# Hybrid network: attention with recurrence, product-key experts, state-space mixing, dilated attention

A Trainium2 kernel in Tile, and a series of changes to it. Each change is traced through the code, then its result is given.

The kernel runs `mixers`, `peer`, `ssd` and `dilated` in turn on one activation tile `x` of 16 × 256 columns. `parts` streams weights through the `w` tag by DMA and splits each block into `wh` and `wl` on ScalarE and VectorE; TensorE multiplies `wh` by the high and low activation halves and `wl` by the high half into PSUM, with up to three parts made ahead. Generators in `self.side`, advanced by `tick`, interleave attention and normalization work with the projections. Each `ada_step` forms one modulation column in `self.mod` from `self.cb`; `self.rate` sets how many steps each weight unit brings, and `ada_until` issues those still missing. Semaphores generated from the tile accesses order the engines, and a tile keeps its slot until its last access.

## The inputs

The reference program's inputs, by name, type and shape:

~~~text
x: float32 [1, 256, 2048]
g_mix: float32 [1, 2048]
w_in: float32 [1, 2048, 3584]
sink: float32 [1, 16]
conv_w: float32 [1, 4, 1024]
conv_b: float32 [1, 1024]
fwd_wa: float32 [1, 16, 64, 64]
fwd_ba: float32 [1, 1024]
fwd_wx: float32 [1, 16, 64, 64]
fwd_bx: float32 [1, 1024]
fwd_lam: float32 [1, 1024]
bwd_wa: float32 [1, 16, 64, 64]
bwd_ba: float32 [1, 1024]
bwd_wx: float32 [1, 16, 64, 64]
bwd_bx: float32 [1, 1024]
bwd_lam: float32 [1, 1024]
g_attn_out: float32 [1, 1024]
g_lru_out: float32 [1, 1024]
w_out: float32 [1, 2048, 2048]
g_ffn: float32 [1, 2048]
w_pq: float32 [1, 2048, 2048]
sub_k1: float32 [1, 8, 128, 128]
sub_k2: float32 [1, 8, 128, 128]
u_emb: float32 [1, 16384, 2048]
v_emb: float32 [1, 16384, 2048]
g_final: float32 [2048]
c_2: float32 [1, 2048]
ada_w_2: float32 [2, 2048, 6144]
ada_b_2: float32 [2, 6144]
ln_g_2: float32 [2, 2048]
ln_b_2: float32 [2, 2048]
a_in_w_2: float32 [1, 2048, 10304]
a_conv_w_2: float32 [1, 4, 6144]
a_conv_b_2: float32 [1, 6144]
a_dt_bias_2: float32 [1, 64]
a_A_log_2: float32 [1, 64]
a_D_2: float32 [1, 64]
a_norm_g_2: float32 [1, 4096]
a_out_w_2: float32 [1, 4096, 2048]
kv_w_2: float32 [2048, 6144]
b_in_w_2: float32 [1, 2048, 4096]
b_out_w_2: float32 [1, 1024, 2048]
~~~

## The kernel

This version passes the check below. Parts that the changes do not touch are left out, as marked.

~~~python
from collections import deque
from contextlib import ExitStack
from itertools import chain
import numpy as np
import concourse.bass as bass
import concourse.tile as tile
from concourse import mybir
F32 = mybir.dt.float32
F32R = mybir.dt.float32r
U32 = mybir.dt.uint32
BF16 = mybir.dt.bfloat16
AF = mybir.ActivationFunctionType
ALU = mybir.AluOpType
AX = mybir.AxisListType
PSUM = bass.MemoryType.PSUM
DRAM = bass.MemoryType.DRAM
D = 2048
S = 256
KT = D // 128
ALPHA = 4.0 ** 0.25
BIG = 1e30
LRU_AT = [1, 4, 7, 9]
GELU_C = (2 / np.pi) ** 0.5
CH = 8
NC = 128 // CH
AHEAD = 3
LEAD = 6
RATE = 0.15, 0.32, 0.22, 0.5
LN_UNITS = {0: 1, 1: 1, 2: 2, 4: 4, 8: 4, 12: 2, 14: 2}
DIL = ((128, 1), (512, 4), (2048, 16))
Q_ORDER = [h for i in range(8) for h in ((i, 4 + i) if i < 4 else (4 + i, 8 + i))]
VEC = {}
NVEC = 0
for _n, _c in (("g_mix", 16), ("conv_w", 32), ("conv_b", 8), ("bias", 32), ("lam", 16),
               ("g_attn", 8), ("g_lru", 8), ("g_ffn", 16), ("g_final", 16), ("sink", 16),
               ("ada_b", 96), ("ln_g", 32), ("ln_b", 32), ("a_conv_w", 192), ("a_conv_b", 48),
               ("a_D", 32), ("norm_g", 32), ("dt_bias", 1), ("A_log", 1)):
    VEC[_n] = (NVEC, NVEC + _c)
    NVEC += _c
def _cols(v):
    return np.asarray(v).reshape(-1, 128).T
def _wtiles(w):
    k, n = w.shape
    return np.ascontiguousarray(w.reshape(k // 128, 128, n // 128, 128).transpose(2, 1, 0, 3))
def _wrows(w, kc, nc):
    k, n = w.shape
    return np.ascontiguousarray(
        w.reshape(k // (128 * kc), kc, 128, n // nc, nc).transpose(3, 0, 2, 1, 4))
def _consts():
# ... lines 50 to 53 left out
    cos = np.tile(np.cos(ang.astype(np.float64)).astype(f).T, (4, 1))
    sin = np.tile(np.sin(ang.astype(np.float64)).astype(f).T, (4, 1))
# ... lines 56 to 72 left out
    c0 = np.concatenate([np.eye(128, dtype=f), np.ones((128, 128), f),
                         np.tile(np.arange(128, dtype=f), (128, 1))], 1)
    return (np.ascontiguousarray(c0, f), np.ascontiguousarray(c1, f), np.ascontiguousarray(c2, f))
def prepare(i):
# ... lines 77 to 109 left out
    def put(n, m):
        lo, hi = VEC[n]
        v[:m.shape[0], lo:hi] = m
    put("g_mix", _cols(i["g_mix"][0]))
    put("conv_w", _cols(i["conv_w"][0]))
# ... lines 115 to 121 left out
    put("sink", np.tile(i["sink"][0][Q_ORDER], (128, 1)))
    put("ada_b", _cols(i["ada_b_2"]))
    put("ln_g", _cols(i["ln_g_2"]))
    put("ln_b", _cols(i["ln_b_2"]))
# ... lines 126 to 130 left out
    put("A_log", i["a_A_log_2"][0][:, None])
    a["vecs"] = v
    a["c0"], a["c1"], a["c2"] = _consts()
    return a
def after(c):
    lo, hi = max(LEAD, c + 4) * CH, min(c + 5, NC) * CH
    return range(lo, max(lo, hi))
def units(a):
    t16, t4 = [KT, 128], [4, 512]
    def three(*ws):
        for k in (0, 8):
            for w in ws:
                yield w[:, k:k + 8, :], [8, 128]
# ... lines 144 to 190 left out
class Route:
    def __init__(self, prog, pool, slots, b):
        self.prog, self.nc, self.rp, self.b, self.slots = prog, prog.nc, pool, b, slots
        self.v = pool.tile([128, 16, 16], F32, name=f"v{b}")
        self.ix = pool.tile([128, 16, 16], U32, name=f"ix{b}")
        self.s = pool.tile([128, 8, 16], F32, name=f"s{b}")
        self.pos = pool.tile([128, 8, 16], U32, name=f"pos{b}")
    def top16(self, v, ix, t):
        nc = self.nc
        nc.vector.max(v[:, 0:8], t)
        nc.vector.max_index(ix[:, 0:8], v[:, 0:8], t)
        nc.vector.match_replace(t, v[:, 0:8], t, -3e38)
        nc.vector.max(v[:, 8:16], t)
        nc.vector.max_index(ix[:, 8:16], v[:, 8:16], t)
    def keys(self, n, ps):
        t = self.rp.tile([128, 128], F32, name="sc", tag="sc", bufs=4)
        self.nc.scalar.activation(t, ps, AF.Copy)
        self.top16(self.v[:, n, :], self.ix[:, n, :], t)
    def pairs(self, h):
        cand = self.rp.tile([128, 16, 16], F32, name="cand", tag="cand", bufs=2)
        self.nc.vector.tensor_tensor(cand, self.v[:, 2 * h, :, None].to_broadcast([128, 16, 16]),
                                     self.v[:, 2 * h + 1, None, :].to_broadcast([128, 16, 16]), op=ALU.add)
        self.top16(self.s[:, h, :], self.pos[:, h, :], cand.rearrange("p i j -> p (i j)"))
    def finish(self, pp):
        nc, rp, s = self.nc, self.rp, self.s
        r = rp.tile([128, 3, 128], F32, name="r", tag="rr", bufs=2)
# ... lines 217 to 219 left out
        ixf = rp.tile([128, 16, 16], BF16, name="ixf", tag="rixf")
        nc.vector.tensor_copy(ixf, self.ix)
        pi = rp.tile([128, 8, 16], U32, name="pi", tag="rpi")
        pf = rp.tile([128, 8, 16], BF16, name="pf", tag="rpf")
        eq = rp.tile([128, 8, 16, 16], BF16, name="eq", tag="req", bufs=2)
        io16 = rp.tile([128, 16], BF16, name="io16", tag="io16")
# ... lines 226 to 228 left out
        for side in range(2):
# ... lines 230 to 235 left out
            pw = rp.tile([128, 128, 16], BF16, name="pw", tag="rpw")
# ... lines 237 to 243 left out
        den = rp.tile([128, 8], F32, name="den", tag="rden")
# ... lines 245 to 247 left out
        pt = pp.tile([128, 3, 128], F32, name="pt", tag="sm")
        for i in range(3):
            nc.tensor.transpose(pt[:, i, :], r[:, i, :], self.prog.ident)
        t = slice(self.b * 128, self.b * 128 + 128)
        nc.scalar.activation(self.slots[:, 0:3, t], pt, AF.Copy)
        nc.scalar.activation(self.slots[:, 3, t], pt[:, 1, :], AF.Copy, scale=-1.0)
class Prog:
    def __init__(self, ctx, tc, a, dbg=None):
# ... lines 256 to 258 left out
        cp = ctx.enter_context(tc.tile_pool(name="const", bufs=1))
        self.wp = ctx.enter_context(tc.tile_pool(name="wp", bufs=2))
        self.mm = ctx.enter_context(tc.tile_pool(name="mm", bufs=3, space=PSUM))
        self.xd = ctx.enter_context(tc.tile_pool(name="dd", bufs=1, space=DRAM)).tile([128, KT, S], F32, name="xd")
        self.vecs = cp.tile([128, NVEC], F32, name="vecs")
        g = VEC["g_mix"][1]
        nc.scalar.dma_start(self.vecs[:, 0:g], a["vecs"][:, 0:g])
        nc.scalar.dma_start(self.vecs[:, g:], a["vecs"][:, g:])
        c0 = self.c0 = cp.tile([128, 384], F32, name="c0")
        self.ident, self.ones, self.iota = c0[:, 0:128], c0[:, 128:256], c0[:, 256:384]
        self.ntmp = 8
        self.mod = cp.tile([128, 96], F32, name="mod")
        self.lnr = cp.tile([128, 2, S], F32, name="lnr")
        self.xs = cp.tile([128, KT, 512], F32R, name="xs")
        self.cb = None
        self.adas, self.rate, self.due = 0, 0.0, 0.0
        self.plan, self.made, self.side = self.parts(), deque(), []
        self.last = None
        self.eps = {}
        for e in (1e-6, 1e-5):
            t = cp.tile([128, 1], F32, name=f"eps{len(self.eps)}")
            nc.vector.memset(t, e)
            self.eps[e] = t
    def vec(self, n, k=None):
        lo, hi = VEC[n]
        return self.vecs[:, lo:hi] if k is None else self.vecs[:, lo + k:lo + k + 1]
    def tmp(self, pool, m=128):
        return pool.tile([128, S], F32, name="tmp", tag="tmp", bufs=self.ntmp)
    def parts(self):
        nc = self.nc
        for src, shape in units(self.a):
            w = self.wp.tile([128] + shape, F32, name="w", tag="w", bufs=3)
            nc.sync.dma_start(w, src)
            step = 1024 // shape[1]
            for k in range(0, shape[0], step):
                wh = self.wp.tile([128, step, shape[1]], F32R, name="wh", tag="wh", bufs=4)
                wl = self.wp.tile([128, step, shape[1]], F32R, name="wl", tag="wl", bufs=4)
                nc.scalar.activation(wh, w[:, k:k + step, :], AF.Copy)
                nc.vector.tensor_tensor(wl, w[:, k:k + step, :], wh.bitcast(F32), op=ALU.subtract)
                yield wh, wl
            self.due += self.rate
            while self.due >= 1:
                self.due -= 1
                self.ada_step()
    def part(self, shape, ahead=AHEAD):
        while len(self.made) <= ahead:
            p = next(self.plan, None)
            if p is None:
                break
            self.made.append(p)
        wh, wl = self.made.popleft()
        assert list(wh.shape) == [128] + shape, (wh.shape, shape)
        return wh, wl
    def tick(self):
        for g in list(self.side):
            if next(g, self) is self:
                self.side.remove(g)
    def drain(self):
        while self.side:
            self.tick()
    def split(self, dst, src):
        nc = self.nc
        nc.scalar.activation(dst[..., 0:S], src, AF.Copy)
        nc.vector.tensor_tensor(dst[..., S:2 * S], src, dst[..., 0:S].bitcast(F32), op=ALU.subtract)
    def mms(self, ps, xs, kt, first=True, last=True):
        nc = self.nc
        for j in range(0, kt, 8):
            wh, wl = self.part([8, 128])
            for k in range(8):
                nc.tensor.matmul(ps, wh[:, k, :], xs[:, j + k, :], start=first and j + k == 0, stop=False,
# ... lines 329 to 331 left out
    def gemm3(self, xs, each, start=False, between=lambda half, i: None):
        nc = self.nc
        pss = [self.mm.tile([128, 512], F32, name="mm", tag="mm") for _ in range(3)]
        def one(ps, w, j, k):
            nc.tensor.matmul(ps, w[0][:, k, :], xs[:, j + k, :], start=j + k == 0, stop=False, skip_group_check=True)
            nc.tensor.matmul(ps[:, 0:S], w[1][:, k, :], xs[:, j + k, 0:S], start=False, stop=j + k == KT - 1,
                             skip_group_check=True)
        for half in range(2):
            if half == 0 and not start:
                each(0)
                ws = [self.part([8, 128], 2 - i) for i in range(3)]
                for k in range(8):
                    for ps, w in zip(pss, ws):
                        one(ps, w, 0, k)
                continue
            for i, ps in enumerate(pss):
                if i == 0 and half == 1:
                    each(1)
                w = self.part([8, 128], AHEAD if half else 0)
                if i == 0 and half == 0:
                    self.begun = each(0)
# ... lines 353 to 356 left out
    def gemm(self, xs, kt=KT):
        ps = self.mm.tile([128, 512], F32, name="mm", tag="mm")
        self.mms(ps, xs, kt)
        return ps
    def evac(self, pool, out, ps, m=128, scale=None):
        nc = self.nc
        lo = self.tmp(pool)
        if scale is None:
            nc.scalar.activation(lo[:m], ps[:m, S:2 * S], AF.Copy)
            nc.vector.tensor_tensor(out, ps[:m, 0:S], lo[:m], op=ALU.add)
        else:
            nc.scalar.activation(lo[:m], ps[:m, S:2 * S], AF.Copy, scale=scale)
            nc.vector.scalar_tensor_tensor(out, ps[:m, 0:S], scale, lo[:m], op0=ALU.mult, op1=ALU.add)
    def queued(self, make):
        if self.last is None:
            i = make()
        else:
            with self.tc.issue_after(self.last):
                i = make()
        self.last, self.pinned = i.ins, i
    def act(self, *args, **kw):
        self.queued(lambda: self.nc.scalar.activation(*args, **kw))
    def ln_tables(self, pin=False):
        self.queued(lambda: self.nc.scalar.preload_act_table_set("natural_log_exp_and_others"))
        if pin:
            self.tc.keep_in_program_order(self.pinned)
    def rstd(self, pool, pp, tiles, n, eps):
        nc = self.nc
        ps = pp.tile([128, S], F32, name="ssum", tag="sm")
        for k, t in enumerate(tiles):
            sq = self.tmp(pool)
            nc.scalar.activation(sq, t, AF.Square)
            nc.tensor.matmul(ps, self.ones, sq, start=k == 0, stop=k == len(tiles) - 1)
        return self.inv(pool, ps, n, eps)
# ... lines 391 to 407 left out
    def square(self, pool, acc, t, first=False):
        if first:
            self.nc.scalar.activation(acc, t, AF.Square)
        else:
            sq = self.tmp(pool)
            self.nc.scalar.activation(sq, t, AF.Square)
            self.nc.vector.tensor_tensor(acc, acc, sq, op=ALU.add)
    def total(self, pp, *tiles):
        ps = pp.tile([128, S], F32, name="ssum", tag="sm")
        for i, t in enumerate(tiles):
            self.nc.tensor.matmul(ps, self.ones, t, start=i == 0, stop=i == len(tiles) - 1)
        return ps
    def norm_split(self, pool, xs, x, g, y, kt, k0=0):
        nc = self.nc
        for k in range(kt):
            t = self.tmp(pool)
            nc.vector.scalar_tensor_tensor(t, x[:, k, :], g[:, k:k + 1], y, op0=ALU.mult, op1=ALU.mult)
            self.split(xs[:, k0 + k, :], t)
    def log1p(self, pool, out, y, shape):
        nc = self.nc
        d = pool.tile(shape, F32, name="lpd", tag="lpd", bufs=1)
        s2 = pool.tile(shape, F32, name="lps", tag="lps", bufs=1)
# ... lines 430 to 438 left out
    def mixers(self, x):
        tc, nc, a = self.tc, self.nc, self.a
        with ExitStack() as st:
            cp = st.enter_context(tc.tile_pool(name="c1", bufs=1))
            tp = st.enter_context(tc.tile_pool(name="t1", bufs=2))
            pp = st.enter_context(tc.tile_pool(name="p1", bufs=4, space=PSUM))
            pq = st.enter_context(tc.tile_pool(name="q1", bufs=1, space=PSUM))
# ... lines 446 to 459 left out
            c1 = cp.tile([128, 1152], F32, name="c1")
            total = pq.tile([128, S], F32, name="po", tag="po")
            def squares(half, i):
                if i == 1:
                    for k in range(8 * half, 8 * half + 8):
                        t = self.tmp(tp)
                        nc.scalar.activation(t, x[:, k, :], AF.Square)
                        nc.tensor.matmul(total, self.ones, t, start=k == 0, stop=k == KT - 1)
# ... lines 468 to 470 left out
            rs = cp.tile([128, S], F32, name="rs")
            rst = cp.tile([128, 2], F32, name="rst")
            def scales():
                self.inv(tp, total, D, 1e-6, out=rs)
                nc.vector.tensor_tensor(cos, cos, rs, op=ALU.mult)
                nc.vector.tensor_tensor(sin, sin, rs, op=ALU.mult)
                pt = pp.tile([128, 2, 128], F32, name="pt", tag="sm")
                for b in range(2):
                    nc.tensor.transpose(pt[:, b, :], rs[:, b * 128:b * 128 + 128], self.ident)
                nc.vector.tensor_copy(rst, pt[:, :, 0])
            sp = cp.tile([128, 16], F32, name="sp")
            spn = cp.tile([128, 16], F32, name="spn")
            nbias = cp.tile([128, 32], F32, name="nbias")
            tiny = cp.tile([128, 1], F32, name="tiny")
            def small():
                za = cp.tile([128, 16], F32, name="za")
# ... lines 487 to 499 left out
            h = cp.tile([128, 8, S], F32, name="h")
            cc = cp.tile([128, 8, S], F32, name="cc", tag="cc")
            gt = cp.tile([128, 8, S], F32, name="gt", tag="gt")
            def pad(ps):
                xr = tp.tile([128, S + 3], F32, name="xr", tag="xr")
                nc.vector.memset(xr[:, 0:2], 0.0)
                nc.vector.memset(xr[:, S + 2:S + 3], 0.0)
                self.evac(tp, xr[:, 2:S + 2], ps)
                return xr
# ... lines 509 to 516 left out
            def lru(p):
                pair = 2 * p, 2 * p + 1
                gates = [tp.tile([128, 4, 128], F32, name="gates", tag="gates") for _ in pair]
# ... lines 520 to 522 left out
                e, ix, av = [tp.tile([128, 2, 2, S], F32, name=i, tag=i) for i in ("e", "ix", "av")]
                for i, n in enumerate(pair):
                    for d in range(2):
                        pa = pp.tile([128, 2, S], F32, name="pa", tag="sm")
# ... lines 527 to 576 left out
            def attend(i):
                yield
                scs, pts = [], []
                for j in range(2):
                    pS = pp.tile([128, 2, S], F32, name="pS", tag="sm")
                    r = slice(64 * j, 64 * j + 64)
                    for b in range(2):
                        nc.tensor.matmul(pS[:, b, :], qt[r, i, b * 128:b * 128 + 128], kt[r, i // 4, :],
                                         start=True, stop=True)
                    sc = tp.tile([128, 2, S], F32, name="sc", tag="sc", bufs=4)
                    scs.append(sc)
                    nc.vector.scalar_tensor_tensor(sc, pS, 0.125, local, op0=ALU.mult, op1=ALU.add)
                    m = tp.tile([128, 8], F32, name="m", tag="m", bufs=4)
# ... lines 590 to 601 left out
                for j in range(2):
                    pt = pp.tile([128, 2, 2, 128], F32, name="pt", tag="sm")
# ... lines 604 to 606 left out
                    pT = tp.tile([128, 2, S], F32, name="pT", tag="pT", bufs=4)
                    pts.append(pT)
                    nc.scalar.activation(pT, pt.rearrange("p k b q -> p k (b q)"), AF.Copy)
                yield
                po = pq.tile([128, S], F32, name="po", tag="po")
# ... lines 612 to 632 left out
            def rope(out, t):
                yield
                pr = pp.tile([128, S], F32, name="pr", tag="sm")
# ... lines 636 to 641 left out
            def turn(out):
                t = self.tmp(tp)
                self.evac(tp, t, self.gemm(xs))
                self.side.append(rope(out, t))
            kt = cp.tile([128, 2, S], F32, name="kt")
# ... lines 647 to 649 left out
            vt = cp.tile([128, 2, S], F32, name="vt")
            pv = [pp.tile([128, S], F32, name="pv", tag="sm") for _ in range(2)]
            for j in range(4):
                wh, wl = self.part([4, S])
                if j % 2:
                    self.tick()
# ... lines 656 to 666 left out
            qt = cp.tile([128, 8, S], F32, name="qt", tag="cc")
            ya = cp.tile([128, 8, S], F32, name="ya", tag="gt")
# ... lines 669 to 674 left out
            def late(n):
                yield
                if n == KT - 4:
                    total2.append(pp.tile([128, S], F32, name="ssum", tag="sm"))
# ... lines 679 to 698 left out
            def attn_out():
                while len(self.side) > 1:
                    yield
                y = self.rstd(tp, pp, [ya[:, k, :] for k in range(8)], 1024, 1e-6)
                yield
                self.norm_split(tp, xs, ya, self.vec("g_attn"), y, 8)
                yield
            self.side.append(attn_out())
            self.ada_start()
            self.rate = RATE[0]
            out(1)
            self.drain()
            self.rate = 0.0
            self.dbg("ya", ya)
            out(0)
            self.drain()
            self.dbg("x1", x)
    def peer(self, x):
        tc, nc, a = self.tc, self.nc, self.a
        HR = 33
        ACT5 = 2
        GROUPS = 3, 4
        TQ = 16
        NQ = S // TQ
        with ExitStack() as st:
            cp = st.enter_context(tc.tile_pool(name="c2", bufs=1))
            tp = st.enter_context(tc.tile_pool(name="t2", bufs=2))
            pp = st.enter_context(tc.tile_pool(name="p2", bufs=2, space=PSUM))
            vp = st.enter_context(tc.tile_pool(name="pv2", bufs=3, space=PSUM))
            dp = st.enter_context(tc.tile_pool(name="d2", bufs=1, space=DRAM))
            xs, xd = self.xs, self.xd
            slots = cp.tile([128, 4, S], F32, name="slots")
            gd = dp.tile([NQ, 128, 128, TQ], F32, name="gd")
            self.ntmp = 4
            hs = {}
            def u(n, ps=None):
                ps = ps or self.gemm(xs)
                h = x[:, n, :] if n < KT else tp.tile([128, S], F32, name="hu", tag="hu", bufs=HR)
                self.evac(tp, h, ps)
                nc.scalar.activation(h, h, AF.Gelu_apprx_tanh)
                hs[n] = h
                self.tick()
            with tc.tile_pool(name="r2", bufs=1) as rp:
                y = self.lnr[:, 0, :]
                def normed(half):
                    k = 8 * half
                    self.norm_split(rp, xs[:, k:k + 8, :], x[:, k:k + 8, :], self.vec("g_ffn")[:, k:k + 8], y, 8)
                nc.scalar.dma_start(xd, x)
                pss = self.gemm3(xs, normed)
                subk = rp.tile([128, 16, 128], F32, name="subk")
                nc.scalar.dma_start(subk, a["subk"])
                route = [Route(self, rp, slots, b) for b in range(2)]
                def keys(n, q):
                    yield
                    pk = pp.tile([128, 2, 128], F32, name="pk", tag="sm")
# ... lines 754 to 763 left out
                for n in range(16):
                    ps = self.gemm(xs) if n > 1 else pss[2 * n]
                    q = rp.tile([128, S], F32, name="q", tag="q", bufs=2)
# ... lines 767 to 776 left out
            def gates(sp):
                def parts(c):
                    o2 = sp.tile([128, 4, 128], F32, name="o2", tag="o2", bufs=sum(GROUPS))
                    o1 = sp.tile([128, 4, 128], F32, name="o1", tag="o1", bufs=sum(GROUPS))
# ... lines 781 to 793 left out
                while c < S or made:
# ... lines 795 to 799 left out
                    for g, o1, o2 in todo:
                        if g % TQ == 0:
                            stage = sp.tile([128, 128, TQ], F32, name="stage", tag="stage")
                        pg = vp.tile([128, 4, 128], F32, name="pg", tag="pv")
# ... lines 804 to 810 left out
            with tc.tile_pool(name="s2", bufs=2) as sp:
# ... lines 812 to 815 left out
            gp = st.enter_context(tc.tile_pool(name="g2", bufs=2))
            def load(c):
                G = gp.tile([128, NQ, CH, TQ], F32, name="G", tag="G")
                nc.sync.dma_start(G, gd[:, :, c * CH:c * CH + CH, :].rearrange("q p i t -> p q i t"))
                return G
            def gated(c, G):
                ps = gp.tile([128, CH, 512], F32R, name="ps", tag="ps")
                for j in range(CH):
                    h = hs.pop(c * CH + j)
                    h3 = h.rearrange("p (q t) -> p q t", q=NQ)
                    nc.vector.tensor_tensor(h3, h3, G[:, :, j, :], op=ALU.mult)
                    self.split(ps[:, j, :], h)
                return ps
            u(n)
            G = load(0)
# ... lines 831 to 835 left out
            xo = []
            self.rate = RATE[1]
            for c in range(NC - 1):
                ps = nxt
                nxt = gated(c + 1, load(c + 1))
                for dq in range(4):
                    pv = [vp.tile([128, 512], F32, name="pv", tag="pv") for _ in range(2)]
                    for i in range(CH // 2):
                        wh, wl = self.part([2, 512])
                        for b in range(2):
                            for j in range(2):
# ... lines 847 to 851 left out
                                nc.tensor.matmul(pv[b], ll, wh[:, j, :], start=False, stop=jj == CH - 1)
                    for b in range(2):
                        o = acc[:, b, dq * 512:dq * 512 + 512]
                        if c == 0:
                            nc.vector.tensor_copy(o, pv[b])
                        else:
                            nc.vector.tensor_tensor(o, o, pv[b], op=ALU.add)
                for n in after(c):
                    u(n)
            self.rate = 0.0
            self.ada_until(48)
            self.ln_tables(True)
            ps, squares, sq = nxt, self.lnr[:, 1, :], []
            for k in range(KT):
                xo.append(tp.tile([128, S], F32, name="hu", tag="hu", bufs=HR))
                nc.scalar.dma_start(xo[k], xd[:, k, :])
            for dq in range(4):
                for k in range(4 * dq, 4 * dq + 4):
                    pt = pp.tile([128, S], F32, name="pt", tag="sm")
                    for b in range(2):
                        nc.tensor.transpose(pt[:, b * 128:b * 128 + 128], acc[:, b, k * 128:k * 128 + 128],
                                            self.ident)
                    nc.vector.tensor_tensor(xo[k], xo[k], pt, op=ALU.add)
                po = [(vp if k < 2 else self.mm).tile([128, 512], F32, name="po", tag="pv" if k < 2 else "mm")
                      for k in range(4)]
                for i in range(CH // 2):
                    wh, wl = self.part([2, 512])
                    for k in range(4):
                        for j in range(2):
                            jj = 2 * i + j
                            e = slice(k * 128, k * 128 + 128)
                            nc.tensor.matmul(po[k], wh[:, j, e], ps[:, jj, :], start=jj == 0, stop=False,
                                             skip_group_check=True)
                            nc.tensor.matmul(po[k][:, 0:S], wl[:, j, e], ps[:, jj, 0:S], start=False,
                                             stop=jj == CH - 1, skip_group_check=True)
                for k in range(4 * dq, 4 * dq + 4):
                    for lo in (0, S):
                        nc.vector.tensor_tensor(xo[k], xo[k], po[k % 4][:, lo:lo + S], op=ALU.add)
                    if k < KT - 4:
                        self.square(tp, squares, xo[k], k == 0)
# ... lines 892 to 895 left out
            gs = cp.tile([128, KT], F32, name="gs")
            nc.vector.tensor_tensor(gs, self.vec("g_final"), self.mod[:, 16:32], op=ALU.mult)
            def modulated(half):
                for k in range(8 * half, 8 * half + 8):
# ... lines 900 to 908 left out
            nc.vector.tensor_copy(self.lnr[:, 1, :], y)
            self.ntmp = 8
    def ada_start(self):
        nc, a = self.nc, self.a
        self.cb = self.cbp.tile([128, D], F32, name="cb", tag="cb")
        c = self.cb
        row = bass.AP(tensor=a["c"].tensor, offset=a["c"].offset, ap=[[0, 128], [1, D]])
        self.tc.keep_in_program_order(nc.scalar.dma_start(c, row))
        t = self.wp.tile([128, D], F32, name="w", tag="w", bufs=3)
        nc.scalar.activation(t, c, AF.Tanh, scale=0.5)
        nc.vector.scalar_tensor_tensor(c, t, 1.0, c, op0=ALU.add, op1=ALU.mult)
    def ada_step(self):
        nc, a = self.nc, self.a
        col = self.adas
        if col == 96:
            return
        self.adas += 1
        w = self.wp.tile([128, D], F32, name="w", tag="w", bufs=3)
        nc.sync.dma_start(w, a["ada"][col])
        nc.vector.scalar_tensor_tensor(w, w, 0.5, self.cb, op0=ALU.mult, op1=ALU.mult,
                                       accum_out=self.mod[:, col:col + 1])
        if self.adas % 48 == 0:
            self.ada_end(col // 48)
    def ada_end(self, layer):
        nc = self.nc
        s = slice(layer * 48, layer * 48 + 48)
        lo = VEC["ada_b"][0] + layer * 48
        nc.vector.tensor_tensor(self.mod[:, s], self.mod[:, s], self.vecs[:, lo:lo + 48], op=ALU.add)
        s = slice(layer * 48 + 16, layer * 48 + 48)
        nc.vector.tensor_scalar(self.mod[:, s], self.mod[:, s], 1.0, None, op0=ALU.add)
    def ada_until(self, n):
        while self.adas < n:
            self.ada_step()
    def modc(self, layer, part, k):
        c = layer * 48 + part * 16 + k
        return self.mod[:, c:c + 1]
    def residual(self, pool, x, n, ps, layer, f):
        nc = self.nc
        g = self.modc(layer, 2, n)
        t = self.tmp(pool)
        nc.scalar.activation(t, ps[:, S:2 * S], AF.Copy, scale=g)
        nc.vector.scalar_tensor_tensor(t, ps[:, 0:S], g, t, op0=ALU.mult, op1=ALU.add)
        nc.vector.scalar_tensor_tensor(x[:, n, :], x[:, n, :], f, t, op0=ALU.mult, op1=ALU.add)
    def ln_start(self, pool, pp, x, acc, last):
        self.ln, self.lns = (pool, pp, x, acc, last), []
    def ln_tile(self, k):
# ... lines 955 to 965 left out
        for j in range(4) if k == 3 else (k,):
            u = x[:, j, :]
            nc.vector.tensor_tensor(u, u, m, op=ALU.subtract)
            if j >= last:
                t = self.tmp(pool)
                nc.scalar.activation(t, u, AF.Square)
                if j == last:
                    self.lns = [pp.tile([128, S], F32, name="lns", tag="sm") for _ in range(2)]
# ... lines 974 to 983 left out
    def ln_later(self, k):
        yield
        self.ln_tile(k)
        yield
# ... lines 988 to 997 left out
    def ln_unit(self, x, k, n):
        nc = self.nc
        t = x[:, k:k + n, :]
        for i, op in ((0, ALU.mult), (1, ALU.subtract)):
            nc.vector.tensor_tensor(t, t, self.lnr[:, i, None, :].to_broadcast([128, n, S]), op=op)
    def ssd(self, x):
        tc, nc, a = self.tc, self.nc, self.a
        xs = self.xs
        with ExitStack() as st:
            cp = st.enter_context(tc.tile_pool(name="c3", bufs=1))
            tp = st.enter_context(tc.tile_pool(name="t3", bufs=2))
            pp = st.enter_context(tc.tile_pool(name="p3", bufs=5, space=PSUM))
            causal = cp.tile([128, 128], F32, name="causal")
            nc.scalar.dma_start(causal, a["c2"][:, 1536:1664])
            cw = cp.tile([128, 240], F32, name="cw")
            lo = VEC["a_conv_w"][0]
            nc.vector.tensor_scalar(cw, self.vecs[:, lo:lo + 240], 0.5, None, op0=ALU.mult)
            negA = cp.tile([64, 1], F32, name="negA")
            nc.scalar.activation(negA, self.vec("A_log")[:64], AF.Exp)
            nc.vector.tensor_scalar(negA, negA, -1.0, None, op0=ALU.mult)
            ys = cp.tile([128, 16, 512], F32R, name="ys")
            yf = cp.tile([128, 16, S], F32, name="yf")
            ac = cp.tile([128, 2, 64], F32, name="ac")
            dtc = cp.tile([128, 2, 64], F32, name="dtc")
            def steps(dp, ps):
                z = dp.tile([64, S], F32, name="z")
                self.evac(tp, z, ps, m=64)
                nc.vector.tensor_scalar(z, z, self.vec("dt_bias")[:64], None, op0=ALU.add)
                e = dp.tile([64, S], F32, name="e")
                nc.vector.scalar_tensor_tensor(e, z, -1.0, z, op0=ALU.mult, op1=ALU.min)
                nc.scalar.activation(e, e, AF.Exp)
                dt = dp.tile([64, S], F32, name="dt")
# ... lines 1030 to 1033 left out
                pt = pp.tile([128, 4, 64], F32, name="pt", tag="sm")
# ... lines 1035 to 1039 left out
            def conv(ci, out):
                ps = pss.pop(0) if pss else self.gemm(xs)
                xr = tp.tile([128, S + 3], F32, name="xr", tag="xr")
                nc.vector.memset(xr[:, 0:3], 0.0)
                self.evac(tp, xr[:, 3:S + 3], ps)
                c = tp.tile([128, S], F32, name="cv", tag="cv")
# ... lines 1046 to 1054 left out
            def xc(g, j):
                return x[:, 4 * (g % 2) + j, :]
            def yg(g, j):
                return x[:, 8 + 4 * (g % 2) + j, :]
            def inner(g):
# ... lines 1060 to 1062 left out
                pc = pp.tile([128, 384], F32, name="pc", tag="sm")
                nc.tensor.matmul(pc[:, 0:256], bt[:, 0:128], ct, start=True, stop=True)
                nc.tensor.matmul(pc[:, 256:384], bt[:, 128:256], ct[:, 128:256], start=True, stop=True)
                cb = cbs[g] = tp.tile([128, 384], F32, name="cb", tag="cb")
                for j in (0, 256):
                    nc.vector.tensor_tensor(cb[:, j:j + 128], pc[:, j:j + 128], causal, op=ALU.mult)
                nc.vector.tensor_copy(cb[:, 128:256], pc[:, 128:256])
                yield
            def by_token(g, j):
                yield
                yield
                px = pp.tile([128, 2, 2, 64], F32, name="px", tag="sm")
# ... lines 1075 to 1077 left out
                xt = xts[g, j] = tp.tile([128, 2, 2, 64], F32, name="xt", tag="xt", bufs=6)
# ... lines 1079 to 1082 left out
            def heads(g, j):
                ms = []
                for i in range(2):
                    h = 8 * g + 2 * j + i
                    pr = pp.tile([128, S], F32, name="pr", tag="sm")
# ... lines 1088 to 1090 left out
                    m = tp.tile([128, 384], F32, name="m", tag="m", bufs=4)
# ... lines 1092 to 1098 left out
                py = pp.tile([128, S], F32, name="py", tag="sm")
                xt = xts.pop((g, j))
                for i, m in enumerate(ms):
                    r = slice(64 * i, 64 * i + 64)
                    nc.tensor.matmul(py[r, :], xt[:, 0, i, :], m[:, 0:256], start=True, stop=False,
                                     skip_group_check=True)
# ... lines 1105 to 1110 left out
            def gate(g, j):
                ps = self.gemm(xs)
                z = zs[g, j] = tp.tile([128, S], F32, name="z", tag="z")
                self.evac(tp, z, ps, scale=0.5)
                t = self.tmp(tp)
                nc.scalar.activation(t, z, AF.Tanh)
                nc.vector.scalar_tensor_tensor(z, t, 1.0, z, op0=ALU.add, op1=ALU.mult)
# ... lines 1118 to 1127 left out
            def first(g, step):
                if step == 0:
                    bs[g] = tp.tile([128, S], F32, name="bt", tag="bt")
                    conv(32 + g, bs[g])
                elif step == 1:
                    cs[g] = tp.tile([128, S], F32, name="ctt", tag="ctt")
# ... lines 1134 to 1139 left out
            with tc.tile_pool(name="d3", bufs=1) as dp:
# ... lines 1141 to 1158 left out
            ga = cp.tile([128, KT], F32, name="ga")
            nc.vector.tensor_scalar(ga, self.vec("g_final"), ALPHA, None, op0=ALU.mult)
            def back(i):
                nc.scalar.dma_start(x[:, 4 * i:4 * i + 4, :], self.xd[:, 4 * i:4 * i + 4, :])
                for k in range(4 * i, 4 * i + 4):
                    nc.vector.scalar_tensor_tensor(x[:, k, :], x[:, k, :], ga[:, k:k + 1], self.lnr[:, 1, :],
                                                   op0=ALU.mult, op1=ALU.mult)
            def out_half(n, half):
                self.mms(po[n], ys if half == 0 else xs, KT, half == 0, half == 1)
# ... lines 1168 to 1170 left out
            for n in range(3):
                po[n] = self.mm.tile([128, 512], F32, name="mm", tag="mm")
# ... lines 1173 to 1184 left out
            for n in range(KT):
                if n >= 3:
                    po[n] = self.mm.tile([128, 512], F32, name="mm", tag="mm")
                    out_half(n, 0)
                if n == KT - 4:
                    self.rate = 0.0
                out_half(n, 1)
                self.residual(tp, x, n, po.pop(n), 0, 1.0)
                self.side.append(self.ln_later(n))
                self.tick()
            self.drain()
            self.ln_stats()
    def dilated(self, x, out):
        tc, nc, a = self.tc, self.nc, self.a
        slopes = (2.0 ** (-8.0 * np.arange(1, 25) / 24)).astype(np.float32).reshape(3, 8)
        sc0 = 128 ** -0.5
        with ExitStack() as st:
            cp = st.enter_context(tc.tile_pool(name="c4", bufs=1))
            tp = st.enter_context(tc.tile_pool(name="t4", bufs=2))
            pp = st.enter_context(tc.tile_pool(name="p4", bufs=5, space=PSUM))
            delta = cp.tile([128, 3, 384], F32, name="delta")
            src = a["c2"][:, 0:1536].rearrange("p (g k) -> p g k", g=3)
            nc.scalar.dma_start(delta[:, :, 0:128], src[:, :, 0:128])
            nc.scalar.dma_start(delta[:, :, 128:384], src[:, :, 256:512])
            x4 = cp.tile([128, KT, 512], F32R, name="x4", tag="x4")
            xs = self.xs
            for k in range(KT):
                if k < 2 or k % 2 == 0:
                    self.ln_unit(x, k, 1 if k < 2 else 2)
                g, b = self.vec("ln_g", k), self.vec("ln_b", k)
                nc.scalar.activation(x[:, k, :], x[:, k, :], AF.Identity, scale=g, bias=b)
                nc.vector.tensor_copy(x4[:, k, 0:S], x[:, k, :])
                nc.vector.tensor_tensor(x4[:, k, S:2 * S], x[:, k, :], x4[:, k, 0:S].bitcast(F32), op=ALU.subtract)
            self.dbg("x4", x)
            def modulate():
                self.rate = 0.0
                self.ada_until(96)
                for k in range(KT):
                    t = self.tmp(tp)
                    nc.vector.tensor_scalar(t, x[:, k, :], self.modc(1, 1, k), self.modc(1, 0, k),
                                            op0=ALU.mult, op1=ALU.add)
                    self.split(xs[:, k, :], t)
                    if k % 2:
                        yield
            v = cp.tile([128, 2, 3072], F32, name="v")
            for n in range(6):
                pv = [pp.tile([128, 512], F32, name="pv", tag="sm") for _ in range(2)]
                if n == 1:
                    self.rate = RATE[3]
                if n == 3:
                    self.side.append(modulate())
                for j in range(8):
                    wh, wl = self.part([2, 512])
                    if j % 2 == 0:
                        self.tick()
                    for k in range(2):
                        for b in range(2):
                            kk = 2 * j + k
                            xh = x4[:, kk, b * 128:b * 128 + 128]
                            xl = x4[:, kk, S + b * 128:S + b * 128 + 128]
                            nc.tensor.matmul(pv[b], xh, wh[:, k, :], start=kk == 0, stop=False)
                            nc.tensor.matmul(pv[b], xh, wl[:, k, :], start=False, stop=False)
                            nc.tensor.matmul(pv[b], xl, wh[:, k, :], start=False, stop=kk == 15)
                for b in range(2):
                    nc.scalar.activation(v[:, b, n * 512:n * 512 + 512], pv[b], AF.Copy)
            self.drain()
            o = self.cbp.tile([128, 8, S], F32, name="o", tag="cb")
            def score(g, h, P, sb, q, k):
                mx, den = sb[:, 0, :], sb[:, 1, :]
                yield
                pS = pp.tile([128, 384], F32, name="pS", tag="sm")
                nc.tensor.matmul(pS[:, 0:128], q[:, 0:128], k[:, 0:128], start=True, stop=True)
                nc.tensor.matmul(pS[:, 128:384], q[:, 128:256], k, start=True, stop=True)
                nc.vector.scalar_tensor_tensor(P[:, g, :], delta[:, g, :], -float(slopes[g, h]) / sc0, pS,
                                               op0=ALU.mult, op1=ALU.add)
                m2 = sb[:, 3 + g, 0:2]
                nc.vector.tensor_reduce(m2[:, 0:1], P[:, g, 0:128], axis=AX.X, op=ALU.max)
                nc.vector.tensor_reduce(m2[:, 1:2], P[:, g, 128:384], axis=AX.X, op=ALU.max)
                nc.vector.tensor_scalar(mx[:, 2 * g:2 * g + 2], m2, -sc0, None, op0=ALU.mult)
                for b, r in ((0, slice(0, 128)), (1, slice(128, 384))):
                    nc.scalar.activation(P[:, g, r], P[:, g, r], AF.Exp, scale=sc0,
                                         bias=mx[:, 2 * g + b:2 * g + b + 1],
                                         accum_out=den[:, 2 * g + b:2 * g + b + 1])
                yield
            def mix(h, P, sb):
# ... lines 1270 to 1287 left out
                for g in range(3):
                    for b, r in ((0, slice(0, 128)), (1, slice(128, 384))):
                        nc.vector.tensor_scalar(P[:, g, r], P[:, g, r], lse[:, 2 * g + b:2 * g + b + 1], None,
                                                op0=ALU.mult)
                yield
                pts = []
                for g in range(3):
                    pt = pp.tile([128, 3, 128], F32, name="pt", tag="sm")
                    for i in range(3):
                        nc.tensor.transpose(pt[:, i, :], P[:, g, i * 128:i * 128 + 128], self.ident)
                    pT = tp.tile([128, 3, 128], F32, name="pT", tag="pT", bufs=3)
                    pts.append(pT)
                    nc.scalar.activation(pT, pt, AF.Copy)
                yield
                po = pp.tile([128, S], F32, name="po", tag="sm")
                for g, pT in enumerate(pts):
                    e = slice((g * 8 + h) * 128, (g * 8 + h) * 128 + 128)
                    nc.tensor.matmul(po, v[:, 0, e], pT[:, 0:2, :].rearrange("p b q -> p (b q)"),
                                     start=g == 0, stop=False, skip_group_check=True)
                    nc.tensor.matmul(po[:, 128:256], v[:, 1, e], pT[:, 2, :], start=False, stop=g == 2,
                                     skip_group_check=True)
                nc.scalar.activation(o[:, h, :], po, AF.Copy)
                yield
            for h in range(8):
                P = tp.tile([128, 3, 384], F32, name="P", tag="P")
                sb = tp.tile([128, 8, 6], F32, name="sb", tag="sb")
                for g in range(3):
                    k = tp.tile([128, S], F32, name="k", tag="k")
                    self.evac(tp, k, self.gemm(x4))
                    self.tick()
                    q = tp.tile([128, S], F32, name="q", tag="q")
# ... lines 1319 to 1322 left out
            os = cp.tile([128, 8, 512], F32R, name="os", tag="x4")
            for h in range(8):
                ps = self.gemm(xs)
                self.tick()
                z = self.tmp(tp)
                self.evac(tp, z, ps, scale=0.5)
                t = self.tmp(tp)
                nc.scalar.activation(t, z, AF.Tanh)
                nc.vector.scalar_tensor_tensor(z, t, 1.0, z, op0=ALU.add, op1=ALU.mult)
                nc.vector.tensor_tensor(z, o[:, h, :], z, op=ALU.mult)
                self.split(os[:, h, :], z)
            self.drain()
            self.ln_start(tp, pp, x, o, 11)
            for n in range(KT):
                ps = self.gemm(os, 8)
                self.residual(tp, x, n, ps, 1, ALPHA)
                self.side.append(self.ln_later(n))
                self.tick()
            self.drain()
            self.ln_stats()
            for k in range(KT):
                if k in LN_UNITS:
                    self.ln_unit(x, k, LN_UNITS[k])
# ... lines 1346 to 1349 left out
def program(tc, a, out):
    nc = tc.nc
    with ExitStack() as ctx:
        p = Prog(ctx, tc, a)
        xp = ctx.enter_context(tc.tile_pool(name="x", bufs=1))
        x = xp.tile([128, KT, S], F32, name="x")
        with tc.tile_pool(name="cb", bufs=1) as p.cbp:
            p.mixers(x)
            p.peer(x)
            p.rate = RATE[2]
            p.ssd(x)
            p.dilated(x, out)
def kernel(**inputs):
# ... lines 1363 to 1366 left out
    a = {n: nc.dram_tensor(n, v.shape, mybir.dt.from_np(v.dtype), kind="ExternalInput").ap()
         for n, v in arrays.items()}
    out = nc.dram_tensor("out", (128, KT, S), F32, kind="ExternalOutput").ap()
# ... lines 1370 to 1375 left out
~~~

## The check

Each version is built for the chip and then run in the instruction-level simulator with its race detector on. The run must end, and the outputs must be finite and agree with the reference within bounds. A version can fail by a data race (a PSUM bank conflict among them), a semaphore race, a deadlock, NaN or inf, wrong values, a read of memory that it has not written, or a refusal by the build. The simulator fills memory that was never written with NaN and refuses most reads of bytes that still belong to an earlier tile. Tile gives a tile its slot at its first write; tiles of one tag take their slots in the order in which the code first writes them, while other ready work may be reordered; a deadlock over slots is found when the kernel is built.

## Change 1, to the kernel above

~~~diff
--- before.py
+++ after.py
@@ -25,7 +25,7 @@
 NC = 128 // CH
 AHEAD = 3
 LEAD = 6
-RATE = 0.15, 0.32, 0.22, 0.5
+RATE = 0.0, 0.33, 0.1, 0.5, 0.4
 LN_UNITS = {0: 1, 1: 1, 2: 2, 4: 4, 8: 4, 12: 2, 14: 2}
 DIL = ((128, 1), (512, 4), (2048, 16))
 Q_ORDER = [h for i in range(8) for h in ((i, 4 + i) if i < 4 else (4 + i, 8 + i))]
@@ -859,7 +859,7 @@
                 for n in after(c):
                     u(n)
             self.rate = 0.0
-            self.ada_until(48)
+            self.ada_until(32)
             self.ln_tables(True)
             ps, squares, sq = nxt, self.lnr[:, 1, :], []
             for k in range(KT):
@@ -1202,6 +1202,7 @@
             cp = st.enter_context(tc.tile_pool(name="c4", bufs=1))
             tp = st.enter_context(tc.tile_pool(name="t4", bufs=2))
             pp = st.enter_context(tc.tile_pool(name="p4", bufs=5, space=PSUM))
+            self.ntmp = 7
             delta = cp.tile([128, 3, 384], F32, name="delta")
             src = a["c2"][:, 0:1536].rearrange("p (g k) -> p g k", g=3)
             nc.scalar.dma_start(delta[:, :, 0:128], src[:, :, 0:128])
@@ -1218,7 +1219,7 @@
             self.dbg("x4", x)
             def modulate():
                 self.rate = 0.0
-                self.ada_until(96)
+                self.ada_until(80)
                 for k in range(KT):
                     t = self.tmp(tp)
                     nc.vector.tensor_scalar(t, x[:, k, :], self.modc(1, 1, k), self.modc(1, 0, k),
@@ -1248,7 +1249,8 @@
                 for b in range(2):
                     nc.scalar.activation(v[:, b, n * 512:n * 512 + 512], pv[b], AF.Copy)
             self.drain()
-            o = self.cbp.tile([128, 8, S], F32, name="o", tag="cb")
+            o = cp.tile([128, 8, S], F32, name="o")
+            self.rate = RATE[4]
             def score(g, h, P, sb, q, k):
                 mx, den = sb[:, 0, :], sb[:, 1, :]
                 yield
@@ -1295,7 +1297,7 @@
                     pt = pp.tile([128, 3, 128], F32, name="pt", tag="sm")
                     for i in range(3):
                         nc.tensor.transpose(pt[:, i, :], P[:, g, i * 128:i * 128 + 128], self.ident)
-                    pT = tp.tile([128, 3, 128], F32, name="pT", tag="pT", bufs=3)
+                    pT = P[:, g, :].rearrange("p (i q) -> p i q", i=3)
                     pts.append(pT)
                     nc.scalar.activation(pT, pt, AF.Copy)
                 yield
@@ -1332,6 +1334,7 @@
                 nc.vector.tensor_tensor(z, o[:, h, :], z, op=ALU.mult)
                 self.split(os[:, h, :], z)
             self.drain()
+            self.ada_until(96)
             self.ln_start(tp, pp, x, o, 11)
             for n in range(KT):
                 ps = self.gemm(os, 8)
~~~

The change resets the `RATE` values, defers `ada_step` work with targets of 32, 80 and 96 columns, gives `o` its own tile in `c4`, sets `ntmp` to 7 and writes `pT` over `P`. Two things are to be checked: whether every `self.mod` column has passed through `ada_end` before `gs`, `modulate` and `residual` read it, and whether each `P[:, g, :]` is overwritten only after its transposes have read it.

`ada_step` calls `ada_end` only under `if self.adas % 48 == 0`, so columns 48 to 95 get their bias, and columns 64 to 95 their 1.0, at step 96. `RATE[0]` is 0.0. The expert loop draws 15 × 8 `[4, 512]` units plus 80 `[16, 128]` units for `u(n)`; 200 × 0.33 is 66 steps, so `ada_end(0)` precedes `gs`. `ssd` has 48 convolution, 32 gate and 32 `out_half` units and a few more, under 12 steps at 0.1. The `v` trips n = 1 and 2 add 4.

`modulate` thus leaves `self.ada_until(80)` with `adas` below 96. Its loop reads columns 48 to 79 as bare dot products, without `ada_b` and, for the factor `self.modc(1, 1, k)`, without the 1.0. Steps resume with `self.rate = RATE[4]`, after the `v` loop, whose ticks have ended `modulate`, so step 96 comes after `xs` has been split.

Each activation into `pT` reads a `pt` that three transposes filled from `P[:, g, :]`, so that overwrite follows its reads. All columns are written; the numbers are finite but wrong.

Verdict: it gives wrong values.

Result: the version gave wrong values.

~~~text
output 0 (1, 256, 2048): relative error 7.151e-01 (under 2e-2 is asked for); farthest at (0, 68, 85): -9.707764625549316 for 5.743410587310791
~~~

## Change 2, to the kernel above

~~~diff
--- before.py
+++ after.py
@@ -25,7 +25,7 @@
 NC = 128 // CH
 AHEAD = 3
 LEAD = 6
-RATE = 0.15, 0.32, 0.22, 0.5
+RATE = 0.0, 0.3, 0.15, 0.5, 0.4
 LN_UNITS = {0: 1, 1: 1, 2: 2, 4: 4, 8: 4, 12: 2, 14: 2}
 DIL = ((128, 1), (512, 4), (2048, 16))
 Q_ORDER = [h for i in range(8) for h in ((i, 4 + i) if i < 4 else (4 + i, 8 + i))]
@@ -859,7 +859,7 @@
                 for n in after(c):
                     u(n)
             self.rate = 0.0
-            self.ada_until(48)
+            self.ada_until(32)
             self.ln_tables(True)
             ps, squares, sq = nxt, self.lnr[:, 1, :], []
             for k in range(KT):
@@ -927,15 +927,12 @@
         nc.sync.dma_start(w, a["ada"][col])
         nc.vector.scalar_tensor_tensor(w, w, 0.5, self.cb, op0=ALU.mult, op1=ALU.mult,
                                        accum_out=self.mod[:, col:col + 1])
-        if self.adas % 48 == 0:
-            self.ada_end(col // 48)
-    def ada_end(self, layer):
-        nc = self.nc
-        s = slice(layer * 48, layer * 48 + 48)
-        lo = VEC["ada_b"][0] + layer * 48
-        nc.vector.tensor_tensor(self.mod[:, s], self.mod[:, s], self.vecs[:, lo:lo + 48], op=ALU.add)
-        s = slice(layer * 48 + 16, layer * 48 + 48)
-        nc.vector.tensor_scalar(self.mod[:, s], self.mod[:, s], 1.0, None, op0=ALU.add)
+        if self.adas % 16 == 0:
+            self.ada_end(self.adas // 16 - 1)
+    def ada_end(self, part):
+        lo = VEC["ada_b"][0] + part * 16
+        m = self.mod[:, part * 16:part * 16 + 16]
+        self.nc.vector.scalar_tensor_tensor(m, m, float(part % 3 > 0), self.vecs[:, lo:lo + 16], op0=ALU.add, op1=ALU.add)
     def ada_until(self, n):
         while self.adas < n:
             self.ada_step()
@@ -1202,6 +1199,7 @@
             cp = st.enter_context(tc.tile_pool(name="c4", bufs=1))
             tp = st.enter_context(tc.tile_pool(name="t4", bufs=2))
             pp = st.enter_context(tc.tile_pool(name="p4", bufs=5, space=PSUM))
+            self.ntmp = 7
             delta = cp.tile([128, 3, 384], F32, name="delta")
             src = a["c2"][:, 0:1536].rearrange("p (g k) -> p g k", g=3)
             nc.scalar.dma_start(delta[:, :, 0:128], src[:, :, 0:128])
@@ -1218,7 +1216,7 @@
             self.dbg("x4", x)
             def modulate():
                 self.rate = 0.0
-                self.ada_until(96)
+                self.ada_until(80)
                 for k in range(KT):
                     t = self.tmp(tp)
                     nc.vector.tensor_scalar(t, x[:, k, :], self.modc(1, 1, k), self.modc(1, 0, k),
@@ -1248,7 +1246,8 @@
                 for b in range(2):
                     nc.scalar.activation(v[:, b, n * 512:n * 512 + 512], pv[b], AF.Copy)
             self.drain()
-            o = self.cbp.tile([128, 8, S], F32, name="o", tag="cb")
+            o = cp.tile([128, 8, S], F32, name="o")
+            self.rate = RATE[4]
             def score(g, h, P, sb, q, k):
                 mx, den = sb[:, 0, :], sb[:, 1, :]
                 yield
@@ -1295,7 +1294,7 @@
                     pt = pp.tile([128, 3, 128], F32, name="pt", tag="sm")
                     for i in range(3):
                         nc.tensor.transpose(pt[:, i, :], P[:, g, i * 128:i * 128 + 128], self.ident)
-                    pT = tp.tile([128, 3, 128], F32, name="pT", tag="pT", bufs=3)
+                    pT = P[:, g, :].rearrange("p (i q) -> p i q", i=3)
                     pts.append(pT)
                     nc.scalar.activation(pT, pt, AF.Copy)
                 yield
@@ -1332,6 +1331,7 @@
                 nc.vector.tensor_tensor(z, o[:, h, :], z, op=ALU.mult)
                 self.split(os[:, h, :], z)
             self.drain()
+            self.ada_until(96)
             self.ln_start(tp, pp, x, o, 11)
             for n in range(KT):
                 ps = self.gemm(os, 8)
~~~

The change finishes the modulation columns in parts of 16, spreads `ada_step` work later under new rates, moves `o` to `c4` and writes `pT` into `P`. Two things are to be checked: whether `ada_end(part)` adds the right bias and constant to each part before `modc` or `gs` reads it, and whether `self.cb` stays intact until the last `ada_step` reads it.

`ada_end(part)` covers the 16 columns from `part * 16` and adds the same 16 columns of `ada_b` plus `float(part % 3 > 0)`: 0 for the shifts, parts 0 and 3, and 1 for parts 1, 2, 4 and 5. It runs at steps 16, 32, 48, 64, 80 and 96. `self.ada_until(32)` ensures that part 1 is finished before `gs`. The expert loop draws 120 + 80 units, 60 steps at 0.3, so part 2 is finished before `residual` in `ssd`. `self.ada_until(80)` ensures that parts 3 and 4 are finished before the loop in `modulate`, and `self.ada_until(96)` part 5 before the last `residual` loop.

`o` is now `cp.tile([128, 8, S], F32, name="o")`, so it no longer asks for the single `cb` slot. `ada_step` writes only `w` and `self.mod`, and `cbp` stays open through `dilated`. `self.cb` is therefore intact at step 96.

The activation into `pT` reads `pt` after all three transposes of `P[:, g, :]`, and the `po` matmuls want that transposed block.

Verdict: it passes the check.

Result: the version passed the check.

## Change 3, to the kernel above

~~~diff
--- before.py
+++ after.py
@@ -25,7 +25,7 @@
 NC = 128 // CH
 AHEAD = 3
 LEAD = 6
-RATE = 0.15, 0.32, 0.22, 0.5
+RATE = 0.0, 0.27, 0.2, 0.5
 LN_UNITS = {0: 1, 1: 1, 2: 2, 4: 4, 8: 4, 12: 2, 14: 2}
 DIL = ((128, 1), (512, 4), (2048, 16))
 Q_ORDER = [h for i in range(8) for h in ((i, 4 + i) if i < 4 else (4 + i, 8 + i))]
@@ -859,7 +859,7 @@
                 for n in after(c):
                     u(n)
             self.rate = 0.0
-            self.ada_until(48)
+            self.ada_until(32)
             self.ln_tables(True)
             ps, squares, sq = nxt, self.lnr[:, 1, :], []
             for k in range(KT):
@@ -1202,6 +1202,7 @@
             cp = st.enter_context(tc.tile_pool(name="c4", bufs=1))
             tp = st.enter_context(tc.tile_pool(name="t4", bufs=2))
             pp = st.enter_context(tc.tile_pool(name="p4", bufs=5, space=PSUM))
+            self.ntmp = 4
             delta = cp.tile([128, 3, 384], F32, name="delta")
             src = a["c2"][:, 0:1536].rearrange("p (g k) -> p g k", g=3)
             nc.scalar.dma_start(delta[:, :, 0:128], src[:, :, 0:128])
@@ -1218,7 +1219,7 @@
             self.dbg("x4", x)
             def modulate():
                 self.rate = 0.0
-                self.ada_until(96)
+                self.ada_until(80)
                 for k in range(KT):
                     t = self.tmp(tp)
                     nc.vector.tensor_scalar(t, x[:, k, :], self.modc(1, 1, k), self.modc(1, 0, k),
@@ -1248,7 +1249,7 @@
                 for b in range(2):
                     nc.scalar.activation(v[:, b, n * 512:n * 512 + 512], pv[b], AF.Copy)
             self.drain()
-            o = self.cbp.tile([128, 8, S], F32, name="o", tag="cb")
+            o = cp.tile([128, 8, S], F32, name="o")
             def score(g, h, P, sb, q, k):
                 mx, den = sb[:, 0, :], sb[:, 1, :]
                 yield
@@ -1295,7 +1296,7 @@
                     pt = pp.tile([128, 3, 128], F32, name="pt", tag="sm")
                     for i in range(3):
                         nc.tensor.transpose(pt[:, i, :], P[:, g, i * 128:i * 128 + 128], self.ident)
-                    pT = tp.tile([128, 3, 128], F32, name="pT", tag="pT", bufs=3)
+                    pT = tp.tile([128, 3, 128], F32, name="pT", tag="pT", bufs=2)
                     pts.append(pT)
                     nc.scalar.activation(pT, pt, AF.Copy)
                 yield
~~~

The change alters `RATE`, lowers the `ada_until` targets to 32 and 80, sets `ntmp` to 4, moves `o` to `c4` and cuts `pT` to two buffers. Two things are to be checked: whether all columns of `self.mod` are written and passed through `ada_end` before `modulate` and `residual` read them, and whether the third `pT` of a head can get a slot before all `po` matmuls are done.

`RATE[0]` is 0.0. The expert loop draws 120 `[4, 512]` and 80 `[16, 128]` units: 200 × 0.27 is 54 steps, enough for `ada_end(0)` before `gs`. `ssd` stays under 120 units, under 24 steps at 0.2, and the `v` trips n = 1 and 2 add 4. `modulate` then sets `self.rate = 0.0` and asks for 80; no later line raises the rate or calls `ada_until`. `adas` ends below 84. `residual(tp, x, n, ps, 1, ALPHA)` reads `self.modc(1, 2, n)`, column 80 + n, and at n = 15 that is column 95, which no `ada_step` wrote.

`ada_end(1)` never runs either, so `modulate` uses columns 48 to 79 without bias and columns 64 to 79 without the 1.0. That fault would show only in the finished output; the unwritten read stops the run first.

The third `pT` waits for the g = 0 matmuls into `po`. These read the first `pT` and `v`, nothing of the third, and the head's three `pt` leave `sm` slots free, so two buffers close no circle.

Verdict: it reads memory that it has not written, or goes out of bounds.

Result: the version read memory that it had not written, or went out of bounds.

~~~text
RuntimeError: Attempt to read data for sbuf tensor mod_71 (id: 8) accessed memory that's uninitialized
~~~

## Change 4, on top of change 2

~~~diff
--- before.py
+++ after.py
@@ -1246,8 +1246,7 @@
                 for b in range(2):
                     nc.scalar.activation(v[:, b, n * 512:n * 512 + 512], pv[b], AF.Copy)
             self.drain()
-            o = cp.tile([128, 8, S], F32, name="o")
-            self.rate = RATE[4]
+            o = self.cbp.tile([128, 8, S], F32, name="o", tag="cb")
             def score(g, h, P, sb, q, k):
                 mx, den = sb[:, 0, :], sb[:, 1, :]
                 yield
~~~

The change returns `o` to the `cb` tag of `self.cbp` and removes the assignment of `RATE[4]` after the `v` projection. Two things are to be checked: whether every `ada_step` that reads `self.cb` comes before the first write of `o` into that slot, and whether columns 80 to 95 of `self.mod` are complete before the last `residual` calls read them.

The `cb` tag has one slot, held by `self.cb` until its last reader. At rates 0.3, 0.15 and 0.5 the expert loop issues 200 × 0.3 = 60 steps, `ssd` under 18 and the `v` loop 4; `modulate` then sets `self.rate = 0.0`. More than ten steps reading `self.cb` are left to `self.ada_until(96)`, which stands after the head and gating loops.

The first write of `o`, `nc.scalar.activation(o[:, h, :], po, AF.Copy)`, needs the `cb` slot, so each `po` keeps its `sm` slot. Five heads fill all five, and the next `pS` gets none. The two `k` and two `q` slots then stay held, so evacuations stop; three `mm` tiles stay full, matmuls stop, and four `wh` and three `w` slots fill. The remaining `ada_step` tiles come later in the `w` order and never load, so `self.cb` is never released and `o` never gets its slot.

Columns 80 to 95 are ordered correctly, since `self.ada_until(96)` precedes the last `residual` loop, but the build cannot reach it.

Verdict: it deadlocks.

Result: the version deadlocked.

~~~text
DeadlockException: Deadlock detected!
Tile o_25603 (needed by I-26200, InstActivation from kernel.py::1307) is waiting for a slot of tag 'cb' of pool 'cb' (bufs=1); all of that tag's slots are held by cb_2263.
Tile pS_27605 (needed by I-27606, InstMatmult from kernel.py::1254) is waiting for a slot of tag 'sm' of pool 'p4' (bufs=5); all of that tag's slots are held by po_26193, po_26544, po_26895, po_27246, po_27597.
Tile k_27663 (needed by I-27709, InstTensorTensor from kernel.py::366) is waiting for a slot of tag 'k' (without tag= or offset=, a tile's tag is its name) of pool 't4' (bufs=2); all of that tag's slots are held by k_27415, k_27550.
[cut]
~~~
